# A change to a kernel

A Trainium2 kernel in raw Bass. Each change is traced through the code before it is run; then its result is given, and at the end why.

## The inputs

From the reference program:

~~~python
D_MODEL = 1024
BATCH = 1
SEQ = 512
DEPTH = 1
GRID_W = 64
CTX_LEN = 256
NA_HEADS = 8
NA_HEAD_DIM = 64
NA_WIDTH = NA_HEADS * NA_HEAD_DIM
NA_KH = 8
NA_KW = 16
NA_QB_W = 16
NA_KB_W = NA_QB_W + NA_KW
NA_NCB = GRID_W // NA_QB_W
HG_HEADS = 4
HG_DK = 128
HG_WIDTH = HG_HEADS * HG_DK
HG_CHUNK = 64
MIX_WIDTH = NA_WIDTH + HG_WIDTH
IN_COLS = 3 * NA_WIDTH + 5 * HG_WIDTH
PEER_HEADS = 8
PEER_NKEYS = 128
PEER_EXPERTS = PEER_NKEYS * PEER_NKEYS
PEER_TOPK = 16
PEER_DQ = 256
PEER_BLOCK = 128
N_MOD = 6
EPS = 1e-6
SB_HEADS = 8
SB_HEAD_DIM = 64
SB_WIDTH = SB_HEADS * SB_HEAD_DIM
MLA_HEADS = 8
MLA_NOPE_DIM = 64
MLA_ROPE_DIM = 32
MLA_V_DIM = 64
MLA_Q_RANK = 384
MLA_KV_RANK = 256
MLA_WIDTH = MLA_HEADS * MLA_V_DIM
MLA_QK_DIM = MLA_NOPE_DIM + MLA_ROPE_DIM
Q_BLOCK = 128
ROPE_BASE = 10000.0
SPLITS = (SB_WIDTH, SB_WIDTH, SB_WIDTH, SB_WIDTH,
          MLA_Q_RANK, MLA_KV_RANK, MLA_ROPE_DIM, MLA_WIDTH,
          D_MODEL, D_MODEL)
IN_WIDTH = int(sum(SPLITS))
def setup_inputs(seed=0):
    out = dict(first_inputs(seed))
    for name, value in second_inputs(seed + 1).items():
        if name != "x":
            out[name + "_2"] = value
    return out
def setup_inputs(seed=0):
    import zlib
    import numpy as np
    out = dict(_drawn_inputs(seed))
    spreads = {}
    factors = {'ctx': 2.833,
     'b_mod': 5.407,
     'norm1': 5.118,
     'norm2': 3.796,
     'na_rpb': 8.0,
     'hg_lb': 5.201,
     'hg_norm': 6.613,
     'b_ada_2': 8.0,
     'norm_gain_2': 8.0,
     'q_norm_gain_2': 8.0,
     'w_uq_2': 6.682,
     'kv_norm_gain_2': 8.0,
     'w_ukv_2': 3.224,
     'w_branch_b_2': 3.332,
     'final_norm_gain_2': 2.773}
    for name, (base, spread) in spreads.items():
        noise = np.random.default_rng([zlib.crc32(name.encode()), seed]).standard_normal(out[name].shape)
        drawn = base * np.exp(spread * noise) if base else spread * noise
        out[name] = jnp.asarray(drawn.astype(out[name].dtype))
    for name, factor in factors.items():
        out[name] = (out[name] * factor).astype(out[name].dtype)
    return out
~~~

## The kernel

This version passes the check below. Parts that the changes do not touch are left out, as marked.

~~~python
from contextlib import ExitStack
import numpy as np
import concourse.bass as bass
from concourse import mybir
F32 = mybir.dt.float32
F32R = mybir.dt.float32r
U32 = mybir.dt.uint32
BF16 = mybir.dt.bfloat16
I32 = mybir.dt.int32
ALU = mybir.AluOpType
ACT = mybir.ActivationFunctionType
AX = mybir.AxisListType
# ... lines 13 to 69 left out
def phase_project(k):
    nc, ps = k.nc, k.ps
    with ExitStack() as ctx:
# ... lines 73 to 141 left out
        at = {name: PIECES1.index((name, 0)) for name, _, _ in PIECE_ORDER}
# ... lines 143 to 216 left out
        def _(pool):
# ... lines 218 to 220 left out
            pool.affine_select(out=k.ident[:], in_=k.zeros[:, 0:P], compare_op=ALU.not_equal, fill=1.0, base=0,
                               pattern=[[-1, P]], channel_multiplier=1).then_inc(consts, 1)
        @block.vector
        def _(dve):
# ... lines 225 to 228 left out
            dve.tensor_tensor(lbt[:, 0, :], lb0, lbt[:, 2, :], ALU.subtract).then_inc(lbs, 1)
            dve.tensor_tensor(lbt[:, 1, :], lb1, lbt[:, 2, :], ALU.subtract).then_inc(lbs, 1)
# ... lines 231 to 261 left out
            def h_lows(y, high, low, s, first):
                dve.wait_ge(scaled, first + KT)
                for t in range(KT):
                    dve.wait_ge(modulated, first + t + 1)
                    link(dve.tensor_scalar(y[:, t, :], y[:, t, :], a1[:, t, s:s + 1], m1[:, t, s:s + 1], ALU.mult, ALU.add))
                    dve.tensor_tensor(low[:, t, :], y[:, t, :], high[:, t, :].bitcast(F32), ALU.subtract).then_inc(lowered, 1)
            def low(p):
                dve.wait_ge(raw_hi, p + 1)
                dve.tensor_tensor(lows[:, p % 2, :], raw_of(p), highs[:, p % 2, :].bitcast(F32), ALU.subtract)\
                   .then_inc(raw_split, 1)
            low(0)
            h_lows(k.xT, h_high, h_low, 0, 0)
            low(1)
            h_lows(ctxT, hc_high, hc_low, 1, KT)
            low(2)
# ... lines 277 to 312 left out
            for p in range(NP):
                if 2 < p + 2 < NP:
                    low(p + 2)
# ... lines 316 to 464 left out
def phase_mix(k):
# ... lines 466 to 468 left out
    N = len(items)
# ... lines 470 to 474 left out
    SLOTS_N = N + 4
    fill = {n: [] for n in range(SLOTS_N)}
    for x, step in enumerate(steps):
        fill[min(x * (SLOTS_N - 1) // len(steps), SLOTS_N - 1)].append(step)
    with ExitStack() as ctx:
# ... lines 480 to 565 left out
        def _(pe):
# ... lines 567 to 679 left out
            for n in range(SLOTS_N):
                if n < N:
                    scores(n)
                for kind, x, s in fill[n]:
# ... lines 684 to 696 left out
        def _(act):
# ... lines 698 to 718 left out
            for n in range(SLOTS_N):
# ... lines 720 to 727 left out
                for kind, x, s in fill[n]:
# ... lines 729 to 758 left out
        def _(dve):
# ... lines 760 to 853 left out
            for n in range(SLOTS_N):
                for kind, x, s in fill[n]:
# ... lines 856 to 863 left out
                for kind, x, s in fill[n]:
# ... lines 865 to 872 left out
DENSE = T - P
# ... lines 874 to 900 left out
def phase_peer(k):
# ... lines 902 to 905 left out
    GE = EXPERT_TILES
    TB = TOKEN_BLOCK
    OUT_T, WQ_T = GE * OUT_G, GE * WQ_G
    with ExitStack() as ctx:
# ... lines 910 to 945 left out
        w_high, w_low = sb("w_high", [P, 2, GE, DENSE], F32R), sb("w_low", [P, 2, GE, DENSE], F32R)
# ... lines 947 to 1041 left out
        def _(pool):
# ... lines 1043 to 1054 left out
            for x in range(WQ_G + U_G):
                if x + OUT_G < SPREAD_AT:
# ... lines 1057 to 1059 left out
                    pool.tensor_tensor(u_low[:, x % 2], u_raw[x % 2][:], u_high[:, x % 2].bitcast(F32),
                                       ALU.subtract).then_inc(u_split, 1)
# ... lines 1062 to 1069 left out
        def _(pe):
# ... lines 1071 to 1149 left out
            def down(g):
# ... lines 1151 to 1153 left out
                for n in range(KT):
                    if g == 0 and n < 4:
                        pe.wait_ge(u_ev, WQ_T + GE * U_G - 3 + n)
                    for j in range(GE):
                        cut = slice(n * P, (n + 1) * P)
                        last = split3(pe, ps[:, n, 0:DENSE], (v_high[:, b, j, cut], v_low[:, b, j, cut]),
                                      (w_high[:, b, j, :], w_low[:, b, j, :]), g == 0 and j == 0, final and j == GE - 1)
# ... lines 1161 to 1176 left out
        def _(act):
# ... lines 1178 to 1188 left out
            def high_w(g):
                act.wait_ge(weighted, g + 1)
                act.activation(w_high[:, g % 2], w[:, g % 2], ACT.Copy).then_inc(w_hi, 1)
# ... lines 1192 to 1267 left out
        def _(dve):
            link = chain(dve, k)
            link(dve.scalar_tensor_tensor(a2[:], k.mod[:, 32:40], 1.0, col(k, "norm2"), ALU.add, ALU.mult))
            def low_out(g):
                dve.wait_ge(u_hi, PIECES_BEFORE + g + 1)
                dve.tensor_tensor(u_low[:, g % 2], u_raw[g % 2][:], u_high[:, g % 2].bitcast(F32), ALU.subtract)\
                   .then_inc(u_split, 1)
            low_out(0)
            for t in range(KT):
                dve.wait_ge(h_hi, TILES_BEFORE + t + 1)
                dve.tensor_tensor(h_low[:, t, :], k.mixT[:, t, :], h_high[:, t, :].bitcast(F32), ALU.subtract).then_inc(h_split, 1)
# ... lines 1279 to 1291 left out
            def h_lows(t):
                dve.wait_ge(h_hi, OUT_TILES + t + 1)
                dve.scalar_tensor_tensor(h_low[:, t, :], full[:, t, :], k.mod[:, 24 + t:25 + t],
                                         h_high[:, t, :].bitcast(F32), ALU.add, ALU.subtract).then_inc(h_split, 1)
# ... lines 1296 to 1352 left out
            def shift(tts, n):
                g = sel[:, tts, 2, :].rearrange("p t (h c) -> p t h c", h=PH)
                size = [P, tts.stop - tts.start, PH, TOPK]
                dve.tensor_tensor(g, top[:, tts], top[:, tts, :, 0:1].to_broadcast(size), ALU.subtract).then_inc(shifted, 1)
# ... lines 1357 to 1374 left out
            def low_u(x):
                dve.wait_ge(u_hi, OUT_PIECES + x + 1)
                dve.wait_ge(u_split, OUT_PIECES + x)
                dve.tensor_tensor(u_low[:, x % 2], u_raw[x % 2][:], u_high[:, x % 2].bitcast(F32), ALU.subtract)\
                   .then_inc(u_split, 1)
            def gate_parts():
                dve.wait_ge(turned_sb, SELF)
                link(dve.tensor_copy(selT[:, 2, :], gateT[:, 0, :]))
                link(dve.tensor_tensor(gateT[:, 1, :], gateT[:, 0, :], selT[:, 2, :], ALU.subtract))
                link(dve.tensor_copy(selT[:, 3, :], gateT[:, 1, :]))
                link(dve.tensor_tensor(selT[:, 4, :], gateT[:, 1, :], selT[:, 3, :], ALU.subtract))
# ... lines 1386 to 1399 left out
            def low_v(g):
                dve.wait_ge(v_hi, g + 1)
                dve.tensor_tensor(v_low[:, g % 2], v_raw[:, g % 2], v_high[:, g % 2].bitcast(F32), ALU.subtract)\
# ... lines 1403 to 1409 left out
            def low_w(g):
                dve.wait_ge(w_hi, g + 1)
                dve.tensor_tensor(w_low[:, g % 2], w[:, g % 2], w_high[:, g % 2].bitcast(F32), ALU.subtract).then_inc(w_split, 1)
# ... lines 1413 to 1466 left out
PIECE = 1024
RAWS = 3
SPLITS = 2
# ... lines 1470 to 1505 left out
TILES2, PIECES2, PROJECTED, ATTENDED = second_tiles()
BY_ACT = {"cq", "ckv", "sq", "sk", "uqm", "kn", "kv", "sz", "ga", "mz", "gb"}
BY_DVE = {"rot", "uqm", "sz", "bra", "mz", "brb", "wo"}
FIRST2 = [j for j in range(len(TILES2)) if j == 0 or TILES2[j][2] != TILES2[j - 1][2]]
def last_tile(piece):
    return max(j for j, t in enumerate(TILES2) if t[2] == piece)
def tile_no(kind, n):
    return next(j for j, t in enumerate(TILES2) if t[0:2] == (kind, n))
def read_by(kinds, upto):
    return sum(t[0] in kinds or (t[0] == "sv" and t[1] == 3 and kinds is BY_ACT) for t in TILES2[:upto])
# ... lines 1516 to 1528 left out
    at = {"cq": 2048, "ckv": 2432, "sq": 0, "sk": 512, "sz": 1536, "mz": 2720, "ga": 3232, "gb": 4256}
# ... lines 1530 to 1551 left out
def second_block(k):
    nc, ps = k.nc, k.ps
    R, S = slice(NOPE, QKD), slice(QKD, QKD + ROPE)
    TT = T // P
    items = [(kind, h, i) for kind in ("stick", "soft") for h in range(NH) for i in range(TT)]
    N = len(items)
    TB = (6, 7)
    with ExitStack() as ctx:
        def sb(name, shape, dt=F32):
            return ctx.enter_context(nc.sbuf_tensor(name, shape, dt))
        raw = sb("w2_raw", [P, RAWS, PIECE])
        whi, wlo = sb("w2_high", [P, SPLITS, PIECE], F32R), sb("w2_low", [P, SPLITS, PIECE], F32R)
        hhi, hlo = sb("h2_high", [P, KT, T], F32R), sb("h2_low", [P, KT, T], F32R)
        Q = sb("sqkv", [P, 12, T])
        M = sb("mqkv", [P, 20, T])
        ghi, glo = sb("g2_high", [P, 5, T], F32R), sb("g2_low", [P, 5, T], F32R)
        w = sb("at_w", [P, 3, T])
        rest = sb("at_rest", [P, 2, T])
        prod = sb("at_prod", [P, T])
        pT = sb("at_wT", [P, 2, T])
        nmax, sums = sb("at_nmax", [P, N]), sb("at_sums", [P, N, 2])
        cmask = sb("causal_mask", [P, 2, P])
        so, mo = sb("stick_out", [P, 4, T]), sb("soft_out", [P, 4, T])
        sig = sb("gate_tmp", [P, T])
        odd_q = sb("odd_query", [P, T])
        sinT, cosT = sb("sinT", [P, T]), sb("cosT", [P, T])
        a3, rope_cols = sb("f_gain", [P, 8]), sb("rope_cols", [P, 2])
        sq, sk, sv = Q[:, 0:4], Q[:, 4:8], Q[:, 8:12]
        q_odd = [mo[:, 2], mo[:, 3], sig[:], odd_q[:]]
        merged = Q[:, 0:8]
        mq, mk, mv = M[:, 0:8], M[:, 8:16], M[:, 16:20]
        full, squares, rt = M[:, 0:8], M[:, 8:16], M[:, 16]
        rt1 = rest[:, 0]
        cq, ckv, rtq, rtkv = M[:, 0:3], M[:, 3:5], M[:, 6], M[:, 7]
        gsq = [M[:, 16 + t] if t < 4 else M[:, 5] for t in range(5)]
        gate_b = M[:, 0:8]
        k_pe, rope_x, rope_s = so[:, 0], mo[:, 0], mo[:, 1]
        pos_i, turns = mo[:, 2].bitcast(I32), mo[:, 3]
        raw_in = k.sem("w2_loaded", RAWS)
        w_high, w_low = k.sem("w2_highs"), k.sem("w2_lows")
        tile_mm, act_read, dve_read = k.sem("t2_mm"), k.sem("t2_act_read"), k.sem("t2_dve_read")
        rope_in, angles, sines = k.sem("rope_loaded"), k.sem("rope_angles"), k.sem("rope_sines")
        n_sq, n_sum, n_eps, n_root, n_y, t_high, t_low = (k.sem(f"n2_{x}") for x in (
            "squared", "summed", "mean", "rooted", "scaled", "highs", "lows"))
        kpe_done, mk_rot = k.sem("k_pe_ready"), k.sem("mk_rot_ready")
        zeroed = k.sem("query_halves_zero")
        made, scored, masked, acted = k.sem("causal_masks"), k.sem("at_scored"), k.sem("at_masked"), k.sem("at_acted")
        ready, turned, turned_sb, summed, stored = (k.sem("at_ready"), k.sem("at_turned"), k.sem("at_turned_sb"),
                                                    k.sem("at_summed"), k.sem("at_stored"))
        gated, m_done = k.sem("gate_done"), k.sem("merged_ready")
        o_done, out_stored = k.sem("out_done"), k.sem("out_stored")
        G0, O0 = KT, KT + 5
        GATE0, MERGED0 = KT + 5, KT + 13
        block = ctx.enter_context(nc.Block())
        def weights(j, block0, n, rows=P):
            p = TILES2[j][2] % SPLITS
            return [(whi[:, p, (block0 + t) * P:(block0 + t) * P + rows], wlo[:, p, (block0 + t) * P:(block0 + t) * P + rows])
                    for t in range(n)]
        def width(n):
            return (items[n][2] + 1) * P
        early, late = list(range(PROJECTED, tile_no("sz", 0))), list(range(tile_no("sz", 0), ATTENDED))
        fill = {n: [] for n in range(N + 4)}
        for x, j in enumerate(early):
            fill[1 + x * 31 // len(early)].append(j)
        for x, j in enumerate(late):
            fill[N // 2 + 4 + x * (N // 2 - 4) // len(late)].append(j)
        @block.sync
        def _(sp):
            sp.dma_start(pos_i[R], k.dram["positions"].to_broadcast([ROPE, T])).then_inc(rope_in, 16)
            sp.dma_start(rope_cols[R], k.dram["rope_cols"]).then_inc(rope_in, 16)
            for i in range(len(PIECES2)):
                if i >= RAWS:
                    sp.wait_ge(w_low, i - RAWS + 1)
                sp.dma_start(raw[:, i % RAWS, :], k.dram["w2"][i]).then_inc(raw_in[i % RAWS], 16)
            o = k.out.rearrange("(k p) t -> p k t", p=P)
            for n in range(0, KT, 2):
                sp.wait_ge(o_done, n + 2)
                sp.dma_start(o[:, n:n + 2, :], full[:, n:n + 2, :]).then_inc(out_stored, 16)
            sp.wait_ge(out_stored, 16 * (KT // 2))
        @block.gpsimd
        def _(pool):
            for j, base in enumerate((0, 1)):
                pool.affine_select(out=cmask[:, j, :], in_=k.zeros[:, 0:P], compare_op=ALU.is_gt, fill=NEG,
                                   base=base, pattern=[[-1, P]], channel_multiplier=1).then_inc(made, 1)
            pool.memset(prod[:, T - 1:T], 1.0).then_inc(made, 1)
            pool.wait_ge(made, 3)
            pool.memset(sq[DH:P], 0.0).then_inc(zeroed, 1)
            for hp, odd in enumerate(q_odd):
                pool.wait_ge(zeroed, hp + 1)
                pool.memset(odd[0:DH], 0.0).then_inc(zeroed, 1)
            pool.wait_ge(zeroed, 5)
# ... lines 1643 to 1648 stand in the diff
                before = [x for x in range(j) if TILES2[x][0] != "sv"]
                if len(before) >= 2:
                    x = before[-2] + 1
                    if n := read_by(BY_ACT, x):
                        pe.wait_ge(act_read, n)
                    if n := read_by(BY_DVE, x):
                        pe.wait_ge(dve_read, n)
                return TB[len(before) % 2]
            def tile(j):
                kind, n, piece = TILES2[j]
                if j in FIRST2:
                    pe.wait_ge(w_low, piece + 1)
                if kind == "sv":
                    for tt in range(TT):
                        for t in range(2):
                            cut = slice(t * 512, (t + 1) * 512)
                            kt, rows = 2 * n + t, slice(tt * P, (tt + 1) * P)
                            last = split3(pe, ps[:, tt, :], (hhi[:, kt, rows], hlo[:, kt, rows]),
                                          (whi[:, piece % SPLITS, cut], wlo[:, piece % SPLITS, cut]), kt == 0, kt == KT - 1)
                    last.then_inc(tile_mm, 1)
                    return
                bank = banks_free(j)
                out = ps[:, bank, :]
                if kind == "kv":
                    rows = slice(n * P, (n + 1) * P)
                    for t in range(2):
                        cut = slice(t * 512, (t + 1) * 512)
                        last = split3(pe, out, (ghi[:, 3 + t, rows], glo[:, 3 + t, rows]),
                                      (whi[:, piece % SPLITS, cut], wlo[:, piece % SPLITS, cut]), t == 0, t == 1)
                    last.then_inc(tile_mm, 1)
                    return
                if kind == "uqm":
                    if j == PROJECTED:
                        pe.wait_ge(t_low, G0 + 5)
                    w3, src = weights(j, 0, 3), [(ghi[:, t, :], glo[:, t, :]) for t in range(3)]
                elif kind == "kn":
                    w3, src = weights(j, 2 * (n % 4), 2), [(ghi[:, 3 + t, :], glo[:, 3 + t, :]) for t in range(2)]
                elif kind in ("bra", "brb"):
                    if n == 0:
                        pe.wait_ge(t_low, GATE0 + (4 if kind == "bra" else 8))
                    w3, src = weights(j, 4 * (n % 2), 4), [(ghi[:, t, :], glo[:, t, :]) for t in range(4)]
                elif kind == "wo":
                    w3, src = weights(j, 0, KT), [(hhi[:, t, :], hlo[:, t, :]) for t in range(KT)]
                else:
                    w3, src = weights(j, 0, KT), [(hhi[:, t, :], hlo[:, t, :]) for t in range(KT)]
                for t in range(len(w3)):
                    if j == 0:
                        pe.wait_ge(t_low, t + 1)
                    if j == tile_no("wo", 0):
                        pe.wait_ge(t_low, MERGED0 + t + 1)
                    last = split3(pe, out, w3[t], src[t], t == 0, t == len(w3) - 1)
                last.then_inc(tile_mm, 1)
            def scores(n):
                kind, h, i = items[n]
                if n >= 2:
                    pe.wait_ge(acted, n - 1)
                if n == 0:
                    pe.wait_ge(act_read, read_by(BY_ACT, PROJECTED))
                if n == N // 2:
                    pe.wait_ge(act_read, read_by(BY_ACT, tile_no("sz", 0)))
                    pe.wait_ge(dve_read, read_by(BY_DVE, tile_no("sz", 0)))
                    pe.wait_ge(mk_rot, 1)
                if n == 0:
                    pe.wait_ge(zeroed, 5)
                if kind == "stick":
                    q, key = q_odd[h // 2] if h % 2 else sq[:, h // 2], sk[:, h // 2]
                else:
                    q, key = mq[0:QKD, h], mk[0:QKD, h]
                pe.matmul(ps[:, n % 2, 0:width(n)], q[:, i * P:(i + 1) * P], key[:, 0:width(n)], start=True,
                          stop=True).then_inc(scored, 1)
            def turn(n):
                pe.wait_ge(ready, n + 1)
                if n >= 2:
                    pe.wait_ge(turned_sb, n - 1)
                for j in range(items[n][2] + 1):
                    last = pe.transpose(ps[:, 2 + n % 2, j * P:(j + 1) * P], w[:, n % 3, j * P:(j + 1) * P], k.ident[:])
                last.then_inc(turned, 1)
            def values(n):
                kind, h, i = items[n]
                v, head = (sv if kind == "stick" else mv), n // TT
# ... lines 1729 to 1735 left out
            for j in range(PROJECTED):
# ... lines 1737 to 1742 left out
            for n in range(N + 4):
# ... lines 1744 to 1749 left out
                for j in fill[n]:
                    tile(j)
            for j in range(ATTENDED, len(TILES2)):
                tile(j)
                kind, n, _ = TILES2[j]
# ... lines 1755 to 1762 left out
        def _(act):
            def high(i):
                act.wait_ge(raw_in[i % RAWS], 16 * (i // RAWS + 1))
                if i >= SPLITS:
                    act.wait_ge(tile_mm, last_tile(i - SPLITS) + 1)
                act.activation(whi[:, i % SPLITS, :], raw[:, i % RAWS, :], ACT.Copy).then_inc(w_high, 1)
            def evac(j):
                kind, n, piece = TILES2[j]
# ... lines 1771 to 1778 left out
                before = [x for x in range(j) if TILES2[x][0] != "sv"]
# ... lines 1780 to 1806 left out
                    act.activation(ghi[:, n, :], (mo if kind == "mz" else so)[:, n, :], ACT.Copy).then_inc(t_high, 1)
            def exps(n):
                kind, h, i = items[n]
                W = width(n)
                act.wait_ge(masked, n + 1)
                if n >= 3:
                    act.wait_ge(turned, n - 2)
                if kind == "stick":
                    if n >= 2:
                        act.wait_ge(ready, n - 1)
                    act.activation(w[:, n % 3, 0:W], ps[:, n % 2, 0:W], ACT.Sigmoid)
                    act.activation(rest[:, n % 2, 0:W], ps[:, n % 2, 0:W], ACT.Sigmoid, scale=-1.0).then_inc(acted, 1)
                else:
                    act.activation(w[:, n % 3, 0:W], ps[:, n % 2, 0:W], ACT.Exp, scale=QKD ** -0.5,
                                   bias=nmax[:, n:n + 1], accum_out=sums[:, n, 0:1]).then_inc(acted, 1)
            def turned_out(n):
                act.wait_ge(turned, n + 1)
                if n >= 2:
                    act.wait_ge(summed, n - 1)
                act.activation(pT[:, n % 2, 0:width(n)], ps[:, 2 + n % 2, 0:width(n)], ACT.Copy).then_inc(turned_sb, 1)
            act.wait_ge(n_eps, 1)
            act.activation(rt, rt, ACT.Sqrt).then_inc(n_root, 1)
            act.wait_ge(n_eps, 2)
            act.activation(rt1, rt1, ACT.Sqrt).then_inc(n_root, 1)
            high(0)
            for t in range(KT):
                act.wait_ge(n_y, t + 1)
                act.activation(hhi[:, t, :], full[:, t, :], ACT.Identity, bias=k.ada[:, t:t + 1]).then_inc(t_high, 1)
            for j in range(PROJECTED):
                kind, n, piece = TILES2[j]
                if j in FIRST2:
                    high(piece + 1)
                evac(j)
                if (kind, n) == ("cq", 2):
                    act.wait_ge(angles, 2)
                    act.activation(sinT[R], sinT[R], ACT.Sin).then_inc(sines, 1)
                    act.activation(cosT[R], cosT[R], ACT.Sin).then_inc(sines, 1)
                if (kind, n) == ("ckv", 1):
                    act.wait_ge(act_read, read_by(BY_ACT, j + 1))
                    for t in range(5):
                        act.activation(gsq[t], M[:, t, :], ACT.Square).then_inc(n_sq, 1)
                if (kind, n) == ("sq", 2):
                    for x, root in enumerate((rtq, rtkv)):
                        act.wait_ge(n_eps, x + 3)
                        act.activation(root, root, ACT.Sqrt).then_inc(n_root, 1)
                if kind == "sk":
                    for t in ((0, 1), (2,), (3,), (4,))[n]:
                        act.wait_ge(n_y, G0 + t + 1)
                        act.activation(ghi[:, t, :], M[:, t, :], ACT.Copy).then_inc(t_high, 1)
            for n in range(N + 4):
                if n < N:
                    exps(n)
                for j in fill[n]:
                    if j in FIRST2:
                        high(TILES2[j][2] + 1)
                if 0 <= n - 2 < N:
                    turned_out(n - 2)
                for j in fill[n - 1] if n else []:
                    evac(j)
            for j in fill[N + 3]:
                evac(j)
            for j in range(ATTENDED, len(TILES2)):
                kind, n, piece = TILES2[j]
                if j in FIRST2 and piece + 1 < len(PIECES2):
                    high(piece + 1)
                evac(j)
                if kind == "brb":
                    act.wait_ge(m_done, n + 1)
                    act.activation(hhi[:, n, :], merged[:, n, :], ACT.Copy).then_inc(t_high, 1)
                if kind == "wo":
                    act.wait_ge(dve_read, read_by(BY_DVE, j + 1))
                    act.activation(squares[:, n, :], k.xT[:, n, :], ACT.Square).then_inc(n_sq, 1)
            act.wait_ge(n_eps, 5)
            act.activation(rt, rt, ACT.Sqrt).then_inc(n_root, 1)
            for t in range(KT):
                act.wait_ge(n_y, O0 + t + 1)
                act.activation(full[:, t, :], full[:, t, :], ACT.Copy,
                               scale=col(k, "final_norm_gain_2", t, t + 1)).then_inc(o_done, 1)
        @block.vector
        def _(dve):
# ... lines 1887 to 1892 stand in the diff
                kind, n, piece = TILES2[j]
                if kind not in BY_DVE:
                    return
                before = [x for x in range(j) if TILES2[x][0] != "sv"]
                bank = ps[:, TB[len(before) % 2], :]
                dve.wait_ge(tile_mm, j + 1)
                if kind in ("rot", "uqm"):
                    dve.tensor_tensor(rope_x[R], bank[R], cosT[R], ALU.mult)
                    dve.tensor_tensor(rope_s[R], bank[S], sinT[S], ALU.mult).then_inc(dve_read, 1)
                    dve.wait_ge(dve_read, read_by(BY_DVE, j + 1))
                    if kind == "rot":
                        dve.tensor_tensor(k_pe[R], rope_x[R], rope_s[R], ALU.add).then_inc(kpe_done, 1)
                    else:
                        link(dve.tensor_tensor(mq[R, n, :], rope_x[R], rope_s[R], ALU.add))
                elif kind in ("sz", "mz"):
                    o = (mo if kind == "mz" else so)[:, n, :]
                    c = n + 4 * (kind == "mz")
                    dve.wait_ge(act_read, read_by(BY_ACT, j + 1))
                    dve.tensor_tensor(sig[:], bank, sig[:], ALU.mult).then_inc(dve_read, 1)
                    dve.wait_ge(dve_read, read_by(BY_DVE, j + 1))
                    dve.tensor_tensor(o, o, sig[:], ALU.mult).then_inc(gated, 1)
                    dve.wait_ge(t_high, GATE0 + c + 1)
                    dve.tensor_tensor(glo[:, n, :], o, ghi[:, n, :].bitcast(F32), ALU.subtract).then_inc(t_low, 1)
                elif kind == "bra":
                    dve.wait_ge(act_read, read_by(BY_ACT, tile_no("ga", n) + 1))
                    dve.tensor_tensor(merged[:, n, :], bank, merged[:, n, :], ALU.mult).then_inc(dve_read, 1)
                elif kind == "brb":
                    dve.wait_ge(act_read, read_by(BY_ACT, tile_no("gb", n) + 1))
                    dve.tensor_tensor(gate_b[:, n, :], bank, gate_b[:, n, :], ALU.mult).then_inc(dve_read, 1)
                    dve.wait_ge(dve_read, read_by(BY_DVE, j + 1))
                    dve.tensor_tensor(merged[:, n, :], merged[:, n, :], gate_b[:, n, :], ALU.add).then_inc(m_done, 1)
                    dve.wait_ge(t_high, MERGED0 + n + 1)
                    dve.tensor_tensor(hlo[:, n, :], merged[:, n, :], hhi[:, n, :].bitcast(F32), ALU.subtract)\
                       .then_inc(t_low, 1)
                else:
                    dve.scalar_tensor_tensor(k.xT[:, n, :], bank, k.ada[:, 16 + n:17 + n], k.xT[:, n, :], ALU.mult,
                                             ALU.add).then_inc(dve_read, 1)
            def rope_angles():
                a, b, c = turns[R], sinT[R], cosT[R]
                dve.wait_ge(rope_in, 32)
                link(dve.tensor_copy(b, pos_i[R]))
                link(dve.tensor_scalar(b, b, rope_cols[R, 0:1], None, ALU.mult))
                link(dve.tensor_scalar(a, b, 1.0 / (2 * np.pi), None, ALU.mult))
                link(dve.tensor_scalar(a, a, 12582912.0, 12582912.0, ALU.add, ALU.subtract))
                for part in TWO_PI:
                    link(dve.scalar_tensor_tensor(b, a, -part, b, ALU.mult, ALU.add))
                link(dve.tensor_scalar(c, b, np.pi / 2, None, ALU.add))
                link(dve.tensor_scalar(a, c, PI_DOWN, -2 * np.pi, ALU.is_gt, ALU.mult))
                link(dve.tensor_tensor(c, c, a, ALU.add))
                dve.tensor_scalar(b, b, PI_DOWN, -PI_DOWN, ALU.min, ALU.max).then_inc(angles, 1)
                dve.tensor_scalar(c, c, PI_DOWN, -PI_DOWN, ALU.min, ALU.max).then_inc(angles, 1)
            def rope_signs():
                b = sinT[R]
                dve.wait_ge(sines, 2)
                link(dve.tensor_scalar(sinT[S], b, rope_cols[R, 1:2], None, ALU.mult))
            def mask(n):
                kind, h, i = items[n]
                W = width(n)
                dve.wait_ge(scored, n + 1)
                diag = ps[:, n % 2, W - P:W]
                if kind == "stick":
                    dve.tensor_tensor(diag, diag, cmask[:, 0, :], ALU.add).then_inc(masked, 1)
                else:
                    link(dve.tensor_tensor(diag, diag, cmask[:, 1, :], ALU.add))
                    link(dve.tensor_reduce(nmax[:, n:n + 1], ps[:, n % 2, 0:W], AX.X, ALU.max, negate=True))
                    dve.tensor_scalar(nmax[:, n:n + 1], nmax[:, n:n + 1], QKD ** -0.5, None, ALU.mult).then_inc(masked, 1)
            def finish(n):
                kind, h, i = items[n]
                W = width(n)
                dve.wait_ge(acted, n + 1)
                if kind == "stick":
                    if n:
                        dve.wait_ge(ready, n)
                    down = prod[:, T - 2::-1] if W == T else prod[:, T - 2:T - 1 - W:-1]
                    link(dve.tensor_tensor_scan(out=down, data0=rest[:, n % 2, W - 1:0:-1], data1=k.zeros[:, 0:W - 1],
                                                initial=1.0, op0=ALU.mult, op1=ALU.add))
                    dve.tensor_tensor(w[:, n % 3, 0:W], w[:, n % 3, 0:W], prod[:, T - W:T], ALU.mult).then_inc(ready, 1)
                else:
                    link(dve.reciprocal(sums[:, n, 1:2], sums[:, n, 0:1]))
                    dve.tensor_scalar(w[:, n % 3, 0:W], w[:, n % 3, 0:W], sums[:, n, 1:2], None, ALU.mult).then_inc(ready, 1)
            def store(head):
                dve.wait_ge(summed, TT * head + TT)
                if head == 0:
                    dve.wait_ge(mk_rot, 1)
                rows = slice(DH * (head % 2), DH * (head % 2) + DH)
                o = (so if head < NH else mo)[rows, head // 2 % 4, :]
                dve.tensor_copy(o, ps[rows, 4 + head % 2, :]).then_inc(stored, 1)
            link(dve.scalar_tensor_tensor(a3[:], k.ada[:, 8:16], 1.0, col(k, "norm_gain_2"), ALU.add, ALU.mult))
            link(dve.tensor_tensor(a3[:], a3[:], col(k, "norm_f"), ALU.mult))
            link(dve.tensor_scalar(rt, ps[:, 0, :], EPS / D, EPS * EPS, ALU.mult, ALU.add))
            dve.scalar_tensor_tensor(rt, ps[:, 1, :], 1.0 / D, rt, ALU.mult, ALU.add).then_inc(n_eps, 1)
            dve.tensor_scalar(rt1, ps[:, 0, :], 1.0 / D, EPS, ALU.mult, ALU.add).then_inc(n_eps, 1)
            dve.wait_ge(n_root, 1)
            link(dve.reciprocal(rt, rt))
            for t in range(KT):
                dve.scalar_tensor_tensor(full[:, t, :], k.xT[:, t, :], a3[:, t:t + 1], rt, ALU.mult, ALU.mult).then_inc(n_y, 1)
                if t == 0:
                    low(0)
                else:
                    dve.wait_ge(t_high, t)
                    dve.scalar_tensor_tensor(hlo[:, t - 1, :], full[:, t - 1, :], k.ada[:, t - 1:t],
                                             hhi[:, t - 1, :].bitcast(F32), ALU.add, ALU.subtract).then_inc(t_low, 1)
            dve.wait_ge(t_high, KT)
            dve.scalar_tensor_tensor(hlo[:, KT - 1, :], full[:, KT - 1, :], k.ada[:, KT - 1:KT],
                                     hhi[:, KT - 1, :].bitcast(F32), ALU.add, ALU.subtract).then_inc(t_low, 1)
            for j in range(PROJECTED):
                kind, n, piece = TILES2[j]
                if j in FIRST2:
                    low(piece + 1)
                if (kind, n) == ("cq", 1):
                    rope_angles()
                if (kind, n) == ("ckv", 1):
                    rope_signs()
                evac(j)
                if (kind, n) == ("sq", 0):
                    dve.wait_ge(n_root, 2)
                    link(dve.reciprocal(rt1, rt1))
                if kind in ("sk", "sv"):
                    t = n + 4 * (kind == "sv")
                    dve.scalar_tensor_tensor(k.xT[:, t, :], k.xT[:, t, :], col(k, "norm_f", t, t + 1), rt1, ALU.mult, ALU.mult)
                if (kind, n) == ("sq", 1):
                    dve.wait_ge(n_sum, 1)
                    for x, (root, bank, size) in enumerate(((rtq, 4, 3 * P), (rtkv, 5, 2 * P))):
                        dve.tensor_scalar(root, ps[:, bank, :], 1.0 / size, EPS, ALU.mult, ALU.add).then_inc(n_eps, 1)
                if (kind, n) == ("sq", 3):
                    dve.wait_ge(n_root, 4)
                    link(dve.reciprocal(rtq, rtq))
                    link(dve.reciprocal(rtkv, rtkv))
                if kind == "sk":
                    for t in ((0, 1), (2,), (3,), (4,))[n]:
                        gain = col(k, "q_norm_gain_2", t, t + 1) if t < 3 else col(k, "kv_norm_gain_2", t - 3, t - 2)
                        dve.scalar_tensor_tensor(M[:, t, :], M[:, t, :], gain, rtq if t < 3 else rtkv, ALU.mult,
                                                 ALU.mult).then_inc(n_y, 1)
                if kind == "sv" and n < 3:
                    for t in ((0, 1), (2, 3), (4,))[n]:
                        dve.wait_ge(t_high, G0 + t + 1)
                        dve.tensor_tensor(glo[:, t, :], M[:, t, :], ghi[:, t, :].bitcast(F32), ALU.subtract).then_inc(t_low, 1)
            dve.wait_ge(made, 3)
            for n in range(N + 4):
                if n < N:
# ... lines 2033 to 2041 stand in the diff
                    evac(j)
            for j in fill[N + 3]:
                evac(j)
            for j in range(ATTENDED, len(TILES2)):
                kind, n, piece = TILES2[j]
                if j in FIRST2 and piece + 1 < len(PIECES2):
                    low(piece + 1)
                evac(j)
            dve.wait_ge(n_sum, 2)
            dve.tensor_scalar(rt, ps[:, 5, :], 1.0 / D, EPS, ALU.mult, ALU.add).then_inc(n_eps, 1)
            dve.wait_ge(n_root, 5)
            link(dve.reciprocal(rt, rt))
            for t in range(KT):
                dve.tensor_tensor(full[:, t, :], k.xT[:, t, :], rt, ALU.mult).then_inc(n_y, 1)
def build(nc, dram, out):
    with ExitStack() as ctx:
        k = Kernel(nc=nc, dram=dram, out=out)
        def sem(name, n=None):
            if n is None:
                return ctx.enter_context(nc.semaphore(name))
            return [ctx.enter_context(nc.semaphore(f"{name}{i}")) for i in range(n)]
        def sb(name, shape, dt=F32, where=ctx):
            return where.enter_context(nc.sbuf_tensor(name, shape, dt))
        k.sem = sem
        k.linked, k.links = sem("dve_linked"), 0
        k.ps = ctx.enter_context(nc.psum_tensor("ps", [P, 8, 512], F32))
        k.xT = sb("xT", [P, KT, T])
        k.cols = sb("cols", [P, NCOL])
        k.ones = sb("ones", [P, P])
        k.zeros = sb("zeros", [P, T])
        k.ident = sb("ident", [P, P])
        k.mod = sb("mod", [P, 48])
        k.sc = sb("silu_c", [P, KT, 2])
        k.ada = sb("ada", [P, 24])
        k.load_x = sem("load_x", 2)
        k.squared, k.summed, k.root_in, k.root_out, k.scaled = (sem(x) for x in ("squared", "summed", "root_in", "root_out", "scaled"))
        k.h_highs, k.h_lows, k.w_highs, k.w_split = sem("h_highs"), sem("h_lows"), sem("weight_highs"), sem("weights_split")
        k.in_slot = sem("slot_transfer", 4)
        first = ctx.enter_context(ExitStack())
        k.mixT = sb("mixT", [P, KT, T], where=first)
        k.u_first = sb("u_first", [P, KT * EXPERT_TILES * P], where=first)
        k.u_in, k.preds, k.table_in = sem("u_loaded", 2), sem("pred_loaded"), sem("rpb_loaded")
        with ExitStack() as hg:
            k.hq = sb("hq", [P, HG, T], where=hg)
            k.fx = [sb(f"fx{d}", [P, HG, T], where=hg) for d in range(2)]
            k.fc = [k.u_first[:, d * HG * C:(d + 1) * HG * C].rearrange("p (h t) -> p h t", h=HG) for d in range(2)]
            k.hgate = sb("hgate", [P, HG, T], where=hg)
            k.ix = sb("ix", [P, 4, 512], where=hg)
            k.ic = sb("ic", [P, 2, 512], where=hg)
            with ExitStack() as na:
                k.qT = sb("qT", [P, 4, T], where=na)
                k.kT = sb("kT", [P, 4, T + C], where=na)
                k.vw = sb("vw", [P, 8, 512], where=na)
                k.vc = sb("vc", [P, 2, 512], where=na)
                k.raws = sb("w1_raw", [P, RAW1, PIECE1], where=na)
                k.toep = k.raws[:].rearrange("p r c -> p (r c)").rearrange("p (a h m) -> p a h m", a=ROWS, h=NH)
                k.mask = sb("win_mask", [P, 3, KB], where=na)
                k.pred = sb("pred", [P, 2, 7, P], mybir.dt.uint8, where=na)
                phase_project(k)
                phase_mix(k)
        k.gates = nc.dram_tensor("gates", [NKEYS, BLOCKS, NKEYS, TOKEN_BLOCK], F32, kind="Internal").ap()
        k.gelu = nc.dram_tensor("gelu_up", [U_G, P, EXPERT_TILES, DENSE], F32, kind="Internal").ap()
        phase_peer(k)
        first.close()
        second_block(k)
def lay_out(inputs):
    f = {n: np.asarray(a) for n, a in inputs.items()}
    def columns(v):
        return np.ascontiguousarray(v.reshape(-1, P).T)
    a = {"xT": f["x"][0].T, "ctxT": f["ctx"][0].T}
    a["cols"] = np.concatenate([columns(f[name]) for name, _ in _COLS], axis=1)
    a["w_mod"] = f["w_mod"][0]
    a["w1"] = np.stack([piece1_of(f["w_in"][0], name, i) for name, i in PIECES1])
    padded = np.pad(f["na_rpb"][0].transpose(1, 0, 2), ((0, 0), (0, 0), (QB, QB)))
    shifted = np.stack([padded[:, :, QB - 1 - q:QB - 1 - q + KB + QB] for q in range(QB)])
    a["rpb_rows"] = np.concatenate([shifted[:, ROWS - 1 - r:2 * ROWS - 1 - r] for r in range(ROWS)]).reshape(P, -1)
    q, key = np.arange(P)[:, None] % QB, np.arange(KB)[None, :]
    a["win_mask"] = np.stack([np.where((key >= first) & (key < first + KB // 2), 0.0, NEG).astype(np.float32)
                              for first in (np.maximum(q - 8, 0), q, np.minimum(q + 8, 16))], axis=1)
    t, s = np.arange(P)[None, :], np.arange(P)[:, None]
# ... lines 2122 to 2149 left out
~~~

## The check

Each version is built for the chip and then run in the instruction-level simulator with its race detector on. The run must end, and the outputs must be finite and agree with the reference within bounds. A version can fail by a data race, a semaphore race, a deadlock, NaN or inf, wrong values, a read of memory that it has not written, or a refusal by the build. The simulator fills memory that was never written with NaN and refuses most reads of bytes that still belong to an earlier tile.

## Change 1, to the kernel above

~~~diff
--- before.py
+++ after.py
@@ -1643,6 +1643,12 @@
             pool.wait_ge(made, 3)
             pool.wait_ge(kpe_done, 1)
             pool.tensor_copy(mk[R], k_pe[R].unsqueeze(1).to_broadcast([ROPE, NH, T])).then_inc(mk_rot, 1)
+            pool.wait_ge(mk_rot, 1)
+            for i in range(TILES2[PROJECTED][2] + 1, TILES2[ATTENDED - 1][2] + 2):
+                pool.wait_ge(w_high, i + 1)
+                pool.wait_ge(w_low, i)
+                pool.tensor_tensor(wlo[:, i % SPLITS, :], raw[:, i % RAWS, :], whi[:, i % SPLITS, :].bitcast(F32),
+                                   ALU.subtract).then_inc(w_low, 1)
         @block.tensor
         def _(pe):
             def banks_free(j):
@@ -1887,6 +1893,8 @@
             link = chain(dve, k)
             def low(i):
                 dve.wait_ge(w_high, i + 1)
+                if i:
+                    dve.wait_ge(w_low, i)
                 dve.tensor_tensor(wlo[:, i % SPLITS, :], raw[:, i % RAWS, :], whi[:, i % SPLITS, :].bitcast(F32),
                                   ALU.subtract).then_inc(w_low, 1)
             def evac(j):
@@ -2033,9 +2041,6 @@
                     mask(n)
                 if 0 <= n - 1 < N:
                     finish(n - 1)
-                for j in fill[n]:
-                    if j in FIRST2:
-                        low(TILES2[j][2] + 1)
                 if n >= TT + 3 and n % TT == 3:
                     store(n // TT - 1)
                 for j in fill[n - 1] if n else []:
~~~

### Trace

1. Hunks, in order.
 - Pool: after the `mk_rot` copy it gains `pool.wait_ge(mk_rot, 1)` and a loop over pieces i. Each trip waits on `w_high` and `w_low`, reads `raw[:, i % 3]` and `whi[:, i % 2]`, writes `wlo[:, i % 2]` and increments `w_low`.
 - Vector `low(i)`: gains `dve.wait_ge(w_low, i)` for i > 0.
 - Vector attention loop: the `low(TILES2[j][2] + 1)` calls over `fill[n]` go, and with them their waits on `w_high`.

2. Does the Pool range cover exactly the removed pieces? The removed calls ran for j in `FIRST2` within `early` and `late`, that is PROJECTED to ATTENDED-1. Let p = piece of tile PROJECTED and q = piece of tile ATTENDED-1. If PROJECTED opens its piece, the calls were p+1, p+2, ..., q+1, and `range(p+1, q+2)` is the same set. `if j == PROJECTED` sits under `kind == "uqm"`, and `weights(j, 0, 3)` starts at column 0, so this tile does open a piece. The projection loop ends with `low(p)`. After attention the vector loop's first call is q+2, provided ATTENDED opens piece q+1. The removed code needed that same boundary for its count to be contiguous, since `low` is called once per piece. `second_tiles` itself is left out.

3. Can `w_low` be raised out of order? `low(0)` makes 1. `low(1)` waits for 1 and makes 2. `low(p)` makes p+1. Pool's first trip, i = p+1, waits `w_low >= p+1` and makes p+2; a middle trip waits for i and makes i+1; the last makes q+2. The vector engine's next `low(q+2)` waits for q+2. Every increment therefore follows the previous one's completion through a wait, across the two engines and within each. The waits of PE (`piece + 1`) and SP (`i - RAWS + 1`) can each be met by one set of increments only.

4. Is the data there when Pool reads it? `high(i)` waits on `raw_in` and then increments `w_high`. Pool waits `w_high >= i + 1`, so both `raw` and `whi` are complete. SP refills raw slot i % 3 with piece i+3 only at `w_low >= i + 1`, which is the completion of Pool's read. ACT overwrites `whi[i % 2]` for piece i+2 after `tile_mm` of piece i, and PE ran those tiles after `w_low >= i + 1`.

5. Is `wlo[i % 2]` free? `high(i)` first waits `tile_mm >= last_tile(i - 2) + 1`, so PE has finished with the slot, and Pool inherits this through `w_high`. The earlier writer, piece i-2, is ordered by `w_low >= i`. The return to the vector engine at q+2 meets the same two waits.

6. Could Pool be stuck before its loop? It needs `made`, `zeroed` and `kpe_done`. `kpe_done` comes from the "rot" tile. The vector projection loop calls `evac(j)`, and of the `BY_DVE` kinds only "rot" can occur before the first "uqm"; `rope_signs()` is run at (ckv, 1), just in time for it. Thus "rot" uses a piece lowered by the vector engine and does not depend on Pool's loop. The `mk_rot` wait is on the immediately preceding copy.

7. Is there a new cycle? Pool's trip i needs ACT's `high(i)`, which needs PE tiles of piece i-2, which need `w_low >= i-1`, an earlier trip. ACT issues `high` in slot n before `evac` of slot n's tiles, one slot later. Pool waits directly on nothing from the attention part of the vector queue, so one dependency is actually lifted from it.

8. Did the removed `w_high` waits protect other vector work? `mask` waits on `scored`, `finish` on `acted` and `ready`, `store` on `summed`. `evac` waits on `tile_mm`, and for "sz" also on `act_read` and `t_high`. For "uqm", the write of `mq[R, n]` over the old `cq`, `ckv` and root columns follows `t_high` and `n_sum` waits in the projection loop, then `tile_mm`, which PE reached only after `t_low >= G0 + 5`. "sz" overwrites `glo`, and its `tile_mm` wait puts earlier PE readers behind it. None needs the removed waits.

9. Is the operand form legal on Pool? All three operands are SBUF, 1024 fp32 elements on 128 partitions; no PSUM. `phase_peer` already gives Pool the same form, `u_raw` minus `u_high...bitcast(F32)` into `u_low`. The Trainium skill's GPSIMD page says each core works on its own 16 partitions in elementwise work, and here each trip also waits for the previous one. Sharing ports with VectorE costs time only. The subtraction of fp32 values gives the same residue.

10. No fault has been found. The riskiest access is Pool's write of `wlo[:, i % SPLITS, :]`, closed by `pool.wait_ge(w_high, i + 1)` with ACT's `tile_mm` wait behind it; the hand-overs of `w_low` are closed by `wait_ge(w_low, i)` on both engines. What remains open is the unprinted tile order. A pass is expected.

Verdict before the run: it passes the check (chance of passing: 88 in 100).

### Result

The version passed the check. It also gave the right result on a Trainium2 chip.

## Why change 1 passed

A near version failed with a data race:

~~~text
RaceCondition: Serialization hazard (Pool instruction with Q7 core 0 reading SBUF partitions 64-79 then Pool instruction with Q7 core 4 reading SBUF partitions 64-79): the earlier instruction is Pool instruction #359 and engine Pool is only synchronized with Pool instructions through #358 when the current instruction issues; two Q7 cores both reading, or both writing, the same 16 SBUF partitions at the same time can corrupt data and hang the Pool engine (seen on trn2 hardware). Make the Pool engine wait for the earlier instruction's completion before it issues the current one.
Earlier instruction:
[cut]
~~~

From that version to this one:

~~~diff
--- before.py
+++ after.py
@@ -1644,4 +1644,5 @@
             pool.wait_ge(kpe_done, 1)
             pool.tensor_copy(mk[R], k_pe[R].unsqueeze(1).to_broadcast([ROPE, NH, T])).then_inc(mk_rot, 1)
+            pool.wait_ge(mk_rot, 1)
             for i in range(TILES2[PROJECTED][2] + 1, TILES2[ATTENDED - 1][2] + 2):
                 pool.wait_ge(w_high, i + 1)
~~~

The easiest place to break was the junction between the old copy and the new loop on Pool. `pool.tensor_copy(mk[R], k_pe[R]...)` uses `R = slice(NOPE, QKD)`; with `MLA_NOPE_DIM = 64` and `MLA_ROPE_DIM = 32`, that is partitions 64 to 95. Counted from the operand's start, Q7 core 0 reads 64-79. The first `pool.tensor_tensor` spans all 128 partitions from 0, so core 4 reads 64-79.

The deciding rule comes from the message: two Q7 cores must not both read, or both write, the same 16 partitions at once, and Pool must wait for the earlier completion. The GPSIMD page adds that consecutive Pool instructions are no barrier between cores.

The near version differs only by the missing `pool.wait_ge(mk_rot, 1)`. Its message gives core 0 then core 4 on 64-79. The text naming the pair is cut, but the one added line waits on the copy's own semaphore and ends the fault, so the earlier instruction is the copy and the later one the first subtraction. The loop's own waits do not cover this: the first `w_high` and `w_low` values come from ACT and the vector engine, and neither has waited for `mk_rot` by then, directly or through another engine. Before the change the copy was Pool's last instruction, so nothing followed it. Later trips keep the same partition map and also wait on the previous `w_low`. The chip run of this version was right; no chip run of the near version is shown.

The trace in hindsight. The pass was reached without the main risk. Step 6 read the decisive line, "The `mk_rot` wait is on the immediately preceding copy", only as a deadlock question. Step 9 reports the page's words, but taking "each core works on its own 16 partitions" as safety on Pool is wrong here, since the cores are counted from the operand's start: the copy starts at 64, so cores 0 and 1 read 64-79 and 80-95, while the subtraction gives those to cores 4 and 5. Step 10 is false in naming `wlo` "The riskiest access"; the near run shows it is the copy-to-loop junction.

Steps 3 to 5 hold when recounted: `w_low` passes p+1, p+2, up to q+2. Steps 2 and 6 rest on the left-out `second_tiles`; the pass settles that this order works in the simulator.

To carry over. When work is added on Pool after an instruction whose operands start at a nonzero partition, work out which Q7 core touches each 16 partitions in both, and look for a completion wait on the earlier one if the cores differ.
